# A change to a kernel

A Trainium2 kernel in Tile. Each change is traced through the code before it is run; then its result is given, and at the end why.

## The inputs

From the reference program:

~~~python
D_MODEL = 1024
BATCH = 1
SEQ = 128
DEPTH = 2
DEC_BATCH = 1
DEC_SEQ = 256
PAST_LEN = 128
GRID_W = 64
NA_HEADS = 8
NA_DH = 64
NA_ROWS = 8
NA_COLS = 16
NA_QCOL_BLOCK = 16
NA_KCOL_BLOCK = 32
DIFF_HEADS = 4
DIFF_DH = 64
RET_HEADS = 8
RET_DH = 64
RET_CHUNK = 128
LRU_WIDTH = 512
LRU_BLOCKS = 8
LRU_CONV = 4
LRU_C = 8.0
N_BRANCH = 4
BRANCH_W = 512
D_FF = 4 * D_MODEL
ROPE_BASE = 10000.0
QUERY_BLOCK = 128
EPS = 1e-6
NEG_INF = -1e30
NA_W = NA_HEADS * NA_DH
DIFF_QK_W = 2 * DIFF_HEADS * DIFF_DH
DIFF_V_W = DIFF_HEADS * 2 * DIFF_DH
RET_W = RET_HEADS * RET_DH
IN_WIDTHS = (NA_W, NA_W, NA_W, DIFF_QK_W, DIFF_QK_W, DIFF_V_W, RET_W, RET_W, RET_W, RET_W, LRU_WIDTH, LRU_WIDTH, N_BRANCH * D_MODEL)
IN_WIDTH = sum(IN_WIDTHS)
kernel_name = "hybrid_flow_backbone_ctx_prefix_step"
~~~

The reference program's inputs, by name, type and shape:

~~~text
x_prompt: float32 [1, 128, 1024]
x_sample: float32 [1, 256, 1024]
cache_na_k: float32 [1, 2, 8, 128, 64]
cache_na_v: float32 [1, 2, 8, 128, 64]
cache_diff_k: float32 [1, 2, 2, 4, 128, 64]
cache_diff_v: float32 [1, 2, 4, 128, 128]
state_ret_fwd: float32 [1, 2, 8, 64, 64]
state_ret_bwd: float32 [1, 2, 8, 64, 64]
state_lru_fwd: float32 [1, 2, 512]
state_lru_bwd: float32 [1, 2, 512]
c: float32 [1, 1024]
c_ctx: float32 [1024]
ada_w: float32 [2, 1024, 6144]
ada_b: float32 [2, 6144]
norm_mix_pre: float32 [2, 1024]
norm_mix_post: float32 [2, 1024]
norm_ffn_pre: float32 [2, 1024]
norm_ffn_post: float32 [2, 1024]
w_in: float32 [2, 1024, 10240]
na_rpb: float32 [2, 8, 15, 31]
diff_lq1: float32 [2, 64]
diff_lk1: float32 [2, 64]
diff_lq2: float32 [2, 64]
diff_lk2: float32 [2, 64]
diff_norm: float32 [2, 128]
ret_theta_fwd: float32 [2, 8]
ret_theta_bwd: float32 [2, 8]
ret_norm: float32 [2, 512]
lru_conv_w: float32 [2, 4, 512]
lru_conv_b: float32 [2, 512]
lru_wa_fwd: float32 [2, 8, 64, 64]
lru_ba_fwd: float32 [2, 512]
lru_wx_fwd: float32 [2, 8, 64, 64]
lru_bx_fwd: float32 [2, 512]
lru_lam_fwd: float32 [2, 512]
lru_wa_bwd: float32 [2, 8, 64, 64]
lru_ba_bwd: float32 [2, 512]
lru_wx_bwd: float32 [2, 8, 64, 64]
lru_bx_bwd: float32 [2, 512]
lru_lam_bwd: float32 [2, 512]
w_branch: float32 [2, 4, 512, 1024]
w_out: float32 [2, 1024, 1024]
mlp_w1: float32 [2, 1024, 4096]
mlp_w2: float32 [2, 4096, 1024]
~~~

## The kernel

This version passes the check below. Parts that the changes do not touch are left out, as marked.

~~~python
import math
from contextlib import ExitStack
import numpy as np
import concourse.bass as bass
import concourse.tile as tile
from concourse import mybir
from concourse._compat import with_exitstack
F32 = mybir.dt.float32
F32R = mybir.dt.float32r
AF = mybir.ActivationFunctionType
ALU = mybir.AluOpType
PSUM = bass.MemoryType.PSUM
DRAM = bass.MemoryType.DRAM
DEPTH = 2
D = 1024
KT = D // 128
NTOK = 384
# ... lines 18 to 21 left out
R_MIX, R_FFN, R_CB, R_CW, R_BAF, R_BXF, R_LF, R_BAB, R_BXB, R_LB, R_SF, R_SB, R_RN, R_DN, R_END = (
# ... lines 23 to 49 left out
class Clock:
    HOP = dict(PE=0.1, ACT=0.14, DVE=0.2, POOL=0.06, SP=0.0)
    def __init__(self):
        self.eng = dict(PE=0.0, ACT=0.0, DVE=0.0, POOL=0.0, SP=0.0, Q=0.0, DMA=0.0)
        self.read = {}
        self.ready, self.used, self.slots, self.by, self.free_at, self.parts = {}, {}, {}, {}, {}, {}
    def alloc(self, t, tag, bufs):
        live = self.slots.setdefault(tag, [])
# ... lines 58 to 76 left out
    def at(self, needs):
        return max((x if isinstance(x, float) else self.when(x, "") for x in needs), default=0.0)
# ... lines 79 to 82 left out
    def note(self, eng, cost, outs, ins, dma=0.0):
# ... lines 84 to 93 left out
        self.eng[eng] = e
# ... lines 95 to 114 left out
        self.clock, self.raw, self.key = clock, raw, key
# ... lines 116 to 149 left out
            return n / 600 * (aps[0].shape[0] / 128 if "tile_position" in k else 1)
# ... lines 151 to 156 left out
def run(gen):
    for _ in gen:
        pass
@with_exitstack
def hybrid_flow_kernel(ctx: ExitStack, tc: tile.TileContext, I, O):
    nc = tc.nc
    cp = ctx.enter_context(tc.tile_pool(name="cp", bufs=1))
    wp = ctx.enter_context(tc.tile_pool(name="wp", bufs=1))
    sp = ctx.enter_context(tc.tile_pool(name="sp", bufs=1))
    ps = ctx.enter_context(tc.tile_pool(name="ps", bufs=1, space=PSUM))
    dp = ctx.enter_context(tc.tile_pool(name="dp", bufs=1, space=DRAM))
    ctx.enter_context(tc.manual_schedule())
    clock = Clock()
    ACT, DVE, POOL = (Engine(clock, e, k) for e, k in ((nc.scalar, "ACT"), (nc.vector, "DVE"), (nc.gpsimd, "POOL")))
    PE, SP = Engine(clock, nc.tensor, "PE"), Engine(clock, nc.sync, "SP")
    act, dve, pool, mm = ACT.activation, DVE, POOL, PE.matmul
    BUFS = {"raw": 2, "wh": 3, "wl": 3}
    def wtile(shape, dt, tag):
        return clock.alloc(wp.tile(shape, dt, tag=tag, name=tag, bufs=BUFS[tag]), tag, BUFS[tag])
    def stile(shape, tag, bufs, dt=F32):
        return clock.alloc(sp.tile(shape, dt, tag=tag, name=tag, bufs=bufs), tag, bufs)
# ... lines 178 to 181 left out
    def half():
        return stile([128, 512], "half", 6)
    def big():
        return stile([128, 1024], "big", 4)
    def small(n, tag="small", bufs=24):
        return stile([128, n], tag, bufs)
    NB = dict(y=6, mm=2)
    def bank(tag="y"):
        return clock.alloc(ps.tile([128, 512], F32, tag=tag, name=tag, bufs=NB[tag]), tag, NB[tag])
# ... lines 191 to 199 left out
    def load_x_tile(l, t):
        x = big()
        SP.dma_start(x, x_src(l, t))
        return x
    ada0 = []
    for t, tag, n in ((wp, "raw", 2), (wp, "raw", 2), (sp, "hh", 1), (sp, "hl", 1)):
        ada0.append(clock.alloc(t.tile([128, 3072 if t is sp else 2048], F32, tag=tag, name=tag, bufs=n), tag, n))
    ada0 = [b[:, c:c + 1024] for b in ada0 for c in range(0, b.shape[1], 1024)]
    def load_ada0(h, k):
        src = I["ada_w"][0, k * 128:(k + 1) * 128, 0:2048].rearrange("p (c h x) -> p h c x", c=2, h=2)[:, h]
        if h and 4 <= k < 7:
            b = [stile([128, 512], "v", 6) for _ in range(2)]
            for c in range(2):
                SP.dma_start(b[c], src[:, c])
            return b
        if h:
            b = stile([128, 1024], "sbd", 1) if k == 7 else wtile([128, 1024], F32, "wh" if k < 2 else "wl")
        else:
            b = ada0[k]
        SP.dma_start(b.rearrange("p (c x) -> p c x", c=2), src)
        return [b[:, 0:512], b[:, 512:1024]]
    def stage_mix_row(eng, r, l):
        eng.dma_start(r[R_MIX:R_MIX + 8], I["norm_mix_pre"][l].rearrange("(r c) -> r c", c=128))
    ada0_cols = [[load_ada0(0, 0)], []]
    ACT.dma_start(rp[0:8], I["c_ctx"].rearrange("(r c) -> r c", c=128))
    ACT.dma_start(rp[8:16], I["c"].rearrange("o (r c) -> (o r) c", c=128))
    ACT.dma_start(ident, I["const"][:, C_ID:C_ID + 128])
    ada0_cols[0].extend(load_ada0(0, k) for k in range(1, 4))
    X = [load_x_tile(0, 0)]
    ada0_cols[0].extend(load_ada0(0, k) for k in range(4, KT))
    rows0 = big()
    br0, R0 = rows0[:, 0:512], rows0[:, 512:1024]
    dve.memset(rows0, 0.0)
    stage_mix_row(POOL, row0, 0)
    for c in range(2):
        src = I["ada_b"][0, c * 1024:(c + 1) * 1024].rearrange("(h u x) -> u h x", h=2, u=2)
        for q in range(2):
            r = 64 * c + q
            POOL.dma_start(br0[r:r + 33:32].rearrange("u (h x) -> u h x", h=2), src)
    def transpose(out, in_, n=128):
        PE.transpose(out, in_, ident[0:n, 0:n])
    condT = cp.tile([128, KT, 32], F32, name="condT")
    dve.memset(condT, 0.0)
    acc0, pt = bank("mm"), bank("mm")
    transpose(pt[:, 0:16], rp[0:16], 16)
    th = small(16)
    act(th, pt[:, 0:16], AF.Tanh, scale=0.5)
# ... lines 247 to 252 stand in the diff
        v = small(n)
        dve.tensor_scalar(v, ss, 1.0 / width, EPS, op0=ALU.mult, op1=ALU.add)
        r = small(n)
        pool.tensor_tensor(r, v, mhalf[:, 0:n], op=ALU.pow)
        return r
    xscr = dp.tile([NTOK, D], F32, name="xscr")
    gscr = {(l, g): dp.tile([2, D], F32, name=f"gscr{l}{g}") for l in range(DEPTH) for g in (1, 2)}
    def stage_rows(l):
        r = rowt[l] = tmp()[0:R_END, 0:128] if l else row0
        for i, (n, row, cnt) in enumerate((("norm_ffn_pre", R_FFN, 8), ("lru_conv_b", R_CB, 4),
                            ("lru_conv_w", R_CW, 16), ("lru_ba_fwd", R_BAF, 4), ("lru_bx_fwd", R_BXF, 4),
# ... lines 264 to 266 left out
            s = I[n]
            s = s[0, l] if n.startswith("state") else s[l]
# ... lines 269 to 272 left out
            (SP if l else POOL).dma_start(r[row:row + cnt], s)
            if i % 2:
                yield
        if l:
            stage_mix_row(SP, r, l)
    rowt = {0: row0}
    def turn_rows(l, p, a=0, b=R_END):
        r, pp = rowt[l], pps[l]
        transpose(p[:, 0:b], r[0:b], b)
        act(pp[:, a:b], p[:, a:b], AF.Copy)
        e = min(b, 16)
        dve.tensor_scalar(pp[:, a:e], pp[:, a:e], math.sqrt(D), None, op0=ALU.mult)
    def stage_params():
# ... lines 286 to 289 left out
        for d, n in enumerate(("ret_theta_fwd", "ret_theta_bwd")):
            s = I[n]
            yield
            SP.dma_start(thv[:, :, d], bass.AP(tensor=s.tensor, offset=s.offset, ap=[[0, 128], [8, 2], [1, 8]]))
        dl = half().rearrange("p (i l c) -> p i l c", i=4, l=2)
        for i, n in enumerate(("diff_lq1", "diff_lk1", "diff_lq2", "diff_lk2")):
            s = I[n]
# ... lines 297 to 335 left out
        for c in (-0.25, 1.0 / 3.0, -0.5, 1.0):
            dve.tensor_mul(po, po, y)
            dve.tensor_scalar(po, po, c, None, op0=ALU.add)
# ... lines 339 to 341 left out
        lp = cp.tile([128, 48], F32, name="lp")
# ... lines 343 to 348 left out
        for l in range(DEPTH):
            for c in range(2):
                dve.tensor_mul(junk, dl[:, 2 * c, l], dl[:, 2 * c + 1, l])
                dve.tensor_reduce(e2[:, 2 * l + c:2 * l + c + 1], junk, mybir.AxisListType.X, ALU.add)
        pool.tensor_tensor(e2, ec[:, 0:4], e2, op=ALU.pow)
        yield (e2,)
        for l in range(DEPTH):
            pp = pps[l]
            li = 0.8 - 0.6 * math.exp(-0.3 * l)
            nlam = cp.tile([128, 1], F32, name=f"nlam{l}")
            dve.tensor_sub(nlam, e2[:, 2 * l + 1:2 * l + 2], e2[:, 2 * l:2 * l + 1])
            dve.tensor_scalar(nlam, nlam, -li, None, op0=ALU.add)
            hb = cp.tile([128, 24], F32, name=f"hb{l}")
            dve.tensor_scalar(hb, pp[:, R_BAF:R_BAF + 24], 0.5, None, op0=ALU.mult)
            dn = cp.tile([128, 1], F32, name=f"dn{l}")
            dve.tensor_scalar(dn, pp[:, R_DN:R_DN + 1], 1.0 - li, None, op0=ALU.mult)
            rn = cp.tile([128, 4], F32, name=f"rn{l}")
            dve.tensor_scalar(rn, pp[:, R_RN:R_RN + 4], 0.5, None, op0=ALU.mult)
            lg = lp[:, 16 * l:16 * l + 16].rearrange("p (d h) -> p d h", d=2)
            lgc = cp.tile([128, 2, 4], F32, name=f"lgc{l}")
            dve.tensor_copy(lgc[0:64], lg[0:64, :, 0::2])
            dve.tensor_copy(lgc[64:128], lg[64:128, :, 1::2])
            nlb = cp.tile([128, 8], F32, name=f"nlb{l}")
            dve.tensor_scalar(nlb, lg[:, 1], -1.0, None, op0=ALU.mult)
            zt = cp.tile([128, 8, 2], F32, name=f"zt{l}")
            for d, col in enumerate((C_ZF, C_ZB)):
                dve.tensor_scalar(zt[:, :, d], lg[:, d], cst[:, col:col + 1], None, op0=ALU.mult)
            act(zt, zt, AF.Exp)
            LP[l].update(nlam=nlam, hb=hb, dn=dn, rn=rn, lg=lg, nlb=nlb, lgc=lgc, zt=zt,
                         kl=lp[:, 32 + 8 * l:40 + 8 * l].rearrange("p (d j) -> p d j", d=2))
            yield
    loads = []
# ... lines 381 to 390 stand in the diff
            ld["pieces"].append(dict(load=ld, sl=sl, dims=dims, fn=fn, pre=pre, op=None, whole=False, home=None, late=False))
        loads.append(ld)
    def issue_loads(n):
        while state["load"] < min(n, len(loads)):
            i = state["load"]
            if i >= BUFS["raw"] and loads[i - BUFS["raw"]]["left"]:
                break
            ld = loads[i]
            raw = wtile([128, 2048], F32, "raw")
            ld["raw"] = ld["view"](raw)
            SP.dma_start(ld["raw"], ld["src"])
            state["load"] += 1
    def split(hi, lo, s, idle=None):
        t, n = clock.eng, _size(s)
        if t["DVE"] + n / 1920 + n / 960 < t["ACT"] + n / 1200:
# ... lines 406 to 408 left out
        r = clock.at((hi,))
        if idle is not None and max(t["POOL"], r) + 0.1 + n / 470 + idle < max(t["DVE"], r) + 0.07 + n / 960:
            pool.tensor_tensor(lo, s, hi, op=ALU.subtract)
        else:
            dve.tensor_sub(lo, s, hi)
# ... lines 414 to 417 left out
    def home_bia():
        b = [stile([128, 640], "bia", 4, F32R)[:, 0:512] for _ in range(4)]
        return b[0:2], b[2:4]
    def home_sbd():
        return [[b[:, 0:512], b[:, 512:1024]] for b in (stile([128, 1024], "sbd", 1, F32R), stile([128, 1024], "big", 4, F32R))]
    def home_256(tags):
        def home():
            return [[stile([128, 392], t, n, F32R)[:, 0:256] for _ in range(4)] for t, n in tags]
        return home
    HOMES = [None, home_256((("setA_q", 4), ("setA_k", 4))), home_256((("setB_x", 4), ("setB_g", 4))),
             home_256((("acc", 8), ("acc", 8)))]
    def mark_first(pieces):
        for i, pc in enumerate(pieces):
            pc["home"], pc["late"] = HOMES[i], i > 0
    def ahead(i):
# ... lines 433 to 439 stand in the diff
            p = stream[state["split"]]
            ld = p["load"]
            if ld["raw"] is None:
                issue_loads(state["load"] + 1)
                if ld["raw"] is None:
                    break
            if p["sl"] is not None:
                s = p["sl"](ld["raw"])
                if p["home"]:
                    hi, lo = p["home"]()
                    for n in range(len(hi)):
                        split(hi[n], lo[n], half_of(s, n))
                else:
                    hi = p["dims"](wtile([128, 1024], F32R, "wh"))
                    lo = p["dims"](wtile([128, 1024], F32R, "wl"))
                    split(hi, lo, s, POOL_WHOLE)
                p["op"] = (hi, lo)
                ld["left"] -= 1
            state["split"] += 1
        issue_loads(len(loads))
    def prepare_steps(i, n, when):
        for j in range(i, n):
            pc = stream[j]
            ld = pc["load"]
            if state["split"] < j:
                yield lambda: None if state["split"] < j else 0.0
            issue_loads(len(loads))
            if not pc["home"]:
                yield lambda: None if not when() or state["split"] < j else clock.at((ld["raw"],))
                prepare(j)
                continue
            yield (ld["raw"],)
            hi, lo = pc["home"]()
            for n in range(len(hi)):
                split(hi[n], lo[n], half_of(pc["sl"](ld["raw"]), n), POOL_SMALL)
                yield (ld["raw"],)
            pc["op"] = (hi, lo)
            ld["left"] -= 1
            state["split"] += 1
    def later(gen, tag, cap=(0, 0)):
        task = dict(gen=gen, tag=tag, cap=cap, need=())
        if cap == (0, 0):
            active.append(task)
        else:
            queue.append(task)
    def advance(task):
        r = next(task["gen"], "end")
        if r == "end":
            active.remove(task)
        else:
            task["need"] = r or ()
# ... lines 491 to 507 stand in the diff
            if max(clock.eng["DVE"], clock.eng["ACT"]) > now + BACKLOG or clock.free("y", 6, 2) > now or state["held"] > 4:
                return
            need = task["need"]
            if need() if callable(need) else clock.at(need) <= now:
                advance(task)
    def drain_side(tag):
        while any(t["tag"] == tag for t in queue + active):
            admit()
            for task in list(active):
                if not callable(task["need"]) or task["need"]():
                    advance(task)
    def run_stream():
        stream.extend(p for ld in loads for p in ld["pieces"])
        whole_loads.extend(p for p in stream if p["sl"] is None)
        i = 0
        while i < len(stream):
            p = stream[i]
            if i:
                prepare(ahead(i))
            if p["pre"]:
                p["pre"]()
            poll()
            n = 1
# ... lines 531 to 538 stand in the diff
            for j in range(i, i + n):
                stream[j]["op"] = None
            i += n
    def greedy(gens, rush=()):
        rush = dict(rush)
        def at(g, need):
            t = need() if callable(need) else clock.at(need)
            return math.inf if t is None else max(t - rush.get(g, 0.0), now)
        todo = [[g, next(g)] for g in gens]
        while todo:
            now = min(clock.eng["ACT"], clock.eng["DVE"])
            c = min(todo, key=lambda c: at(*c))
            r = next(c[0], "end")
            if r == "end":
# ... lines 553 to 555 left out
    def tail_products(f, ops, done):
        for t in range(3):
# ... lines 558 to 560 left out
            for s, n in order:
                f(s, t, n, *ops[s])
                yield (clock.eng["PE"],)
                if s == 3:
                    done.append((t, n))
    def products(i, order, rd, f):
        for s, h in order:
            def need():
                if len(rd) <= h or stream[i + s]["op"] is None:
                    return None
                hi, lo = stream[i + s]["op"]
                return max(rd[h], clock.eng["PE"], clock.at((lo[-1] if isinstance(lo, list) else lo,)))
            yield need
            f(s, *stream[i + s]["op"])
    def hl_tiles():
        t = (stile([128, KT, NTOK], "hh", 1, F32R), stile([128, KT, NTOK], "hl", 1, F32R))
        clock.parts.update((x.name, KT) for x in t)
# ... lines 578 to 580 left out
    def square(v, s):
        if v.space == PSUM or clock.eng["ACT"] < clock.eng["DVE"]:
            act(stile([128, 512], "vctx", 1), v, AF.Square, accum_out=s)
# ... lines 584 to 590 left out
    def post_norm(x, t, y, G, done):
# ... lines 592 to 602 left out
        dve.tensor_mul(d[1], y[1], G[q][1])
        yield (r,)
        for n in range(2):
            xs = halves(x)[n]
            dve.scalar_tensor_tensor(xs, d[n], r, xs, op0=ALU.mult, op1=ALU.add)
    def pre_norm_a(x, tag, out, banks=None):
# ... lines 609 to 615 left out
        xn = [half() for _ in range(2)]
        dve.tensor_scalar(xn[0], x[:, 0:512], r, None, op0=ALU.mult)
        act(xn[1], x[:, 512:1024], AF.Copy, scale=r)
        for n in range(2):
            yield (xn[n],)
            out.append(banks[n] if banks else bank(tag))
            for j in range(4):
                transpose(out[n][:, j * 128:(j + 1) * 128], xn[n][:, j * 128:(j + 1) * 128])
    def pre_norm_b(t, H, AB, ps_, rd):
        q = min(t, 1)
        hh, hl = H
        dst = slice(t * 128, (t + 1) * 128)
        for n in range(2):
            p = ps_[n]
            yield lambda n=n, p=p: clock.at((p, AB[n][0])) if n < len(AB) else None
            A, B = AB[n]
            hf = half()
            on_act = clock.eng["ACT"] < clock.eng["DVE"]
            for j in range(4):
                k = n * 4 + j
                s = slice(j * 128, (j + 1) * 128)
                if on_act:
                    act(hf[:, s], p[:, s], AF.Identity, scale=A[:, k, q:q + 1], bias=B[:, k, q:q + 1])
                else:
                    dve.tensor_scalar(hf[:, s], p[:, s], A[:, k, q:q + 1], B[:, k, q:q + 1], op0=ALU.mult, op1=ALU.add)
            hv = hf.rearrange("p (j c) -> p j c", j=4)
            yield (hf,)
            split(hh[:, n * 4:n * 4 + 4, dst], hl[:, n * 4:n * 4 + 4, dst], hv)
            rd.append(clock.at((hl,)))
    def pre_norm(x, t, H, AB, tag, rd):
# ... lines 646 to 705 stand in the diff
    def gain_tiles(l, g):
        G = []
        for q in range(2):
            G.append([stile([128, 512], "v", 6) for _ in range(2)])
            for n in range(2):
                s = gscr[l, g][q:q + 1, n * 512:(n + 1) * 512]
                SP.dma_start(G[q][n], s.to_broadcast([128, 512]))
        return G
    def triple(p, pairs):
        n = len(pairs)
        for i, (ah, al, bh, bl) in enumerate(pairs):
# ... lines 717 to 721 left out
    def add_proj_cm(l, c0, n, H, evac, pre=None):
        def piece(i):
            def fn(hi, lo):
                p = bank("mm")[:, 0:NTOK]
                hh, hl = H()
                yield from triple(p, [(hi[:, k], lo[:, k], hh[:, k], hl[:, k]) for k in range(KT)])
                evac(i, p)
            return fn
        for i in range(0, n, 2):
            src = I["w_in"][l][:, c0 + i * 128:c0 + i * 128 + 256].rearrange("(k p) c -> p k c", p=128)
            add_load(src, lambda raw: raw.rearrange("p (k c) -> p k c", k=KT),
                     [((lambda v, s=s: v[:, :, s * 128:(s + 1) * 128]),
                       (lambda t: t.rearrange("p (k c) -> p k c", k=KT)),
                       piece(i + s), pre if i + s == 0 else None) for s in range(2)])
    def add_proj_tm(l, c0, H, evac, first=False):
        st = {}
        def part(i, t, hi, lo):
            hh, hl = H()
            if i == 0:
                st[t] = bank()
                state["held"] += 1
            tk = slice(t * 128, (t + 1) * 128)
            p = st[t][:, (i % 2) * 256:(i % 2) * 256 + 256] if first else st[t]
            n, k0 = (4, (i // 2) * 4) if first else (2, i * 2)
            for kk in range(n):
                k = k0 + kk
                wh, wl = half_of(hi, kk), half_of(lo, kk)
                mm(p, hh[:, k, tk], wh, start=i + kk == 0, stop=False)
# ... lines 750 to 754 left out
        def piece(kq):
            def fn(hi, lo):
                for t in range(3):
                    part(kq, t, hi, lo)
                    yield
            return fn
        for khalf in range(2):
            src = I["w_in"][l][khalf * 512:(khalf + 1) * 512, c0:c0 + 512].rearrange("(k p) c -> p k c", p=128)
# ... lines 763 to 773 left out
    def add_layer(l):
        S = {}
        P = lambda k: LP[l][k]
# ... lines 777 to 861 left out
        def diff_head(h):
            pr, rb = h // 2, 64 * (h % 2)
# ... lines 864 to 867 left out
            at = big()
            atv = at[:, 0:768].rearrange("p (b t c) -> p b t c", b=3, t=2)
            def combine(er):
                (e0, s0), (e1, s1) = er
                yield (s0, s1)
                r0, r1 = inverse(s0), inverse(s1)
# ... lines 874 to 948 left out
            return stile([128, 392], "acc", 8)
# ... lines 950 to 958 left out
            dve.tensor_scalar(xd[:, 0:NL], xp[:, 0:NL], cw(0), P("pp")[:, R_CB + j:R_CB + j + 1], op0=ALU.mult, op1=ALU.add)
# ... lines 960 to 990 left out
        def lru_tile(j):
# ... lines 992 to 1028 left out
            for d in range(2):
# ... lines 1030 to 1032 left out
                st = P("pp")[:, (R_SF, R_SB)[d] + j:(R_SF, R_SB)[d] + j + 1]
# ... lines 1034 to 1057 left out
        def rg_evac(j, p):
# ... lines 1059 to 1064 left out
            if j == 0:
                S["sbd"] = stile([128, 1024], "sbd", 1)
                pool.memset(S["sbd"], 0.0)
                sbd = S["sbd"].rearrange("p (d j c) -> p d j c", d=2, j=4)
# ... lines 1069 to 1085 left out
        def ret_pair(j):
# ... lines 1087 to 1128 left out
            sbd = S["sbd"].rearrange("p (d j c) -> p d j c", d=2, j=4)
# ... lines 1130 to 1196 left out
        def na_pair(j):
# ... lines 1198 to 1255 left out
            p = bank()
# ... lines 1257 to 1261 left out
            o = bank()[:, 0:384]
            vs = [S["nv"][1], S["nv"][2], vc]
            hsl = [slice((2 * j + hh) * 64, (2 * j + hh) * 64 + 64) for hh in range(2)]
            for hh in range(2):
                mm(o[64 * hh:64 * hh + 64, 0:128], S["nv"][0][:, hsl[hh]], pts[hh][:, 768:896],
                   start=True, stop=True, tile_position=(0, 64 * hh))
            for b in range(3):
                for hh in range(2):
                    mm(o[64 * hh:64 * hh + 64, 128:384], vs[b][:, hsl[hh]], ptv[hh][:, b].rearrange("p t c -> p (t c)"),
                       start=b == 0, stop=b == 2, tile_position=(0, 64 * hh))
# ... lines 1272 to 1275 left out
        acc, th = {}, {}
        def gate_evac(i, p):
            t = stile([128, NTOK], "th", 4)
            act(t, p, AF.Tanh, scale=0.5)
            th[i] = t
        def split_m(d):
            mh, ml = S["M"]
            act(mh[:, d], acc[d], AF.Copy, scale=0.5)
            dve.scalar_tensor_tensor(ml[:, d], acc[d], 0.5, mh[:, d], op0=ALU.mult, op1=ALU.subtract)
        def add_gate_branch(bi, ykey, first, last):
            Y = {}
            def split_y(j):
                yh, yl = stile([128, NTOK], "yh", 4, F32R), stile([128, NTOK], "yl", 4, F32R)
                split(yh, yl, S[ykey][j])
                Y["h"].append(yh)
                Y["l"].append(yl)
            def split_task():
                Y["h"], Y["l"] = [], []
                yield lambda: S["yfree"]
                S["yfree"] = False
                for j in range(4):
                    yield lambda: S[ykey][j] is not None
                    split_y(j)
# ... lines 1299 to 1308 stand in the diff
                        d = 2 * dd + s
                        p = bank("mm")[:, 0:NTOK]
                        c = slice(s * 128, (s + 1) * 128)
                        yield from triple(p, [(hi[:, k, c], lo[:, k, c], Y["h"][k], Y["l"][k]) for k in range(4)])
                        if first:
                            acc[d] = atile()[:, 0:NTOK]
                            dve.scalar_tensor_tensor(acc[d], th[d], 1.0, p, op0=ALU.add, op1=ALU.mult)
                        else:
                            t = th[d]
                            dve.scalar_tensor_tensor(t, t, 1.0, p, op0=ALU.add, op1=ALU.mult)
                            (dve if last else pool).tensor_tensor(acc[d], acc[d], t, op=ALU.add)
                    if dd == 3:
                        S["yfree"] = True
                    if last and dd == 2:
                        S["M"] = hl_tiles()
                    if last and dd >= 2:
                        for d in range(4) if dd == 2 else range(4, 8):
                            split_m(d)
                return fn
            for dq in range(2):
                add_proj_cm(l, 6144 + bi * 1024 + dq * 512, 4, H, lambda i, p, dq=dq: gate_evac(dq * 4 + i, p))
                src = I["w_branch"][l, bi][:, dq * 512:(dq + 1) * 512].rearrange("(k p) c -> p k c", p=128)
                add_load(src, lambda raw: raw.rearrange("p (k c) -> p k c", k=4),
                         [((lambda v, s=s: v[:, :, s * 256:(s + 1) * 256]),
                           (lambda t: t.rearrange("p (k c) -> p k c", k=4)),
                           piece(dq * 2 + s), need_y if dq + s == 0 else None) for s in range(2)])
            S["split_" + ykey] = split_task
        def out_mm(k, t, hi, lo, banks=(0, 1)):
            mh, ml = S["M"]
            tk = slice(t * 128, (t + 1) * 128)
            for n in banks:
                p, wh, wl = S["y"][t][n], half_of(hi, n), half_of(lo, n)
                mm(p, mh[:, k, tk], wh, start=k == 0, stop=False)
                mm(p, ml[:, k, tk], wh, start=False, stop=False)
                mm(p, mh[:, k, tk], wl, start=False, stop=k == KT - 1)
        def add_out():
            def piece(k):
                def fn(hi, lo):
                    if k == 0:
                        S["y"] = [[bank() for _ in range(2)] for _ in range(3)]
                    for t in range(3):
                        out_mm(k, t, hi, lo)
                        yield
                return fn
            for k in range(0, KT, 2):
                src = I["w_out"][l][k * 128:(k + 2) * 128].rearrange("(k p) c -> p k c", p=128)
# ... lines 1355 to 1360 left out
        def out_tail(i):
            prepare(i + 4)
            ops = [stream[i + s]["op"] for s in range(4)]
            done = []
            S["H2"] = S["M"]
            rd = [[], [], []]
            def rows_(t):
                yield from post_norm(S["X"][t], t, S["y"][t], S["G"], done)
                yield from pre_norm(S["X"][t], t, S["H2"], (S["A2"], S["B2"]), "y", rd[t])
            def ups(t):
                hh, hl = S["H2"]
                tk = slice(t * 128, (t + 1) * 128)
                p = []
                def part(s, hi, lo):
                    if not p:
                        p.append(bank("mm"))
                    c = slice((s // 2) * 256, (s // 2) * 256 + 256)
                    for kk in range(4):
                        k = (s % 2) * 4 + kk
                        wh, wl = half_of(hi, kk), half_of(lo, kk)
                        mm(p[0][:, c], hh[:, k, tk], wh, start=s + kk == 0, stop=False)
                        mm(p[0][:, c], hl[:, k, tk], wh, start=False, stop=False)
                        mm(p[0][:, c], hh[:, k, tk], wl, start=False, stop=s == 3 and kk == 3)
                yield from products(i + 4, ((0, 0), (2, 0), (1, 1), (3, 1)), rd[t], part)
                p = p[0]
                yield (p,)
                r = half()
# ... lines 1388 to 1393 left out
            def turn(t, r, tag):
                yield (r,)
                p = bank(tag)
# ... lines 1397 to 1399 left out
                if t < 2:
                    sh, sl = (stile([128, 640], "bia", 4, F32R)[:, 0:512] for _ in range(2))
                else:
                    b = stile([128, 1024], "sbd", 1, F32R)
                    sh, sl = b[:, 0:512], b[:, 512:1024]
                act(sh, p, AF.Copy)
                dve.tensor_sub(sl, p, sh)
                for f in range(4):
                    s_[f, t] = (sh[:, f * 128:(f + 1) * 128], sl[:, f * 128:(f + 1) * 128])
            tail = tail_products(lambda s, t, n, hi, lo: out_mm(KT - 4 + s, t, hi, lo, (n,)), ops, done)
# ... lines 1410 to 1416 stand in the diff
        def up_mm(p, tk, hi, lo):
            hh, hl = S["H2"]
            yield from triple(p[:, tk], [(hi[:, k], lo[:, k], hh[:, k, tk], hl[:, k, tk]) for k in range(KT)])
        def up_evac(f, p):
            p = p[:, 0:NTOK]
            r = tmp()[:, 0:NTOK]
            act(r, p, AF.Relu)
            dve.tensor_mul(r, r, p)
            sh = stile([128, NTOK], "yh", 4, F32R)
            sl = stile([128, NTOK], "yl", 4, F32R)
            act(sh, r, AF.Copy)
            dve.tensor_sub(sl, r, sh)
            for t in range(3):
                s_[f, t] = (sh[:, t * 128:(t + 1) * 128], sl[:, t * 128:(t + 1) * 128])
        def down_mm(f, t, hi, lo, banks=(0, 1)):
            sh, sl = s_[f, t]
            for n in banks:
                p, wh, wl = S["z"][t][n], half_of(hi, n), half_of(lo, n)
                mm(p, sh, wh, start=f == 0, stop=False)
                mm(p, sl, wh, start=False, stop=False)
                mm(p, sh, wl, start=False, stop=f == 31)
        def add_mlp():
            def up(f):
                def fn(hi, lo):
                    p = bank("mm")
                    yield from up_mm(p, slice(0, NTOK), hi, lo)
                    up_evac(f, p)
                return fn
            def down(f):
                def fn(hi, lo):
                    for t in range(3):
                        down_mm(f, t, hi, lo)
                        yield
                return fn
            def w1(f):
                src = I["mlp_w1"][l][:, f * 128:f * 128 + 256].rearrange("(k p) c -> p k c", p=128)
                add_load(src, lambda raw: raw.rearrange("p (k c) -> p k c", k=KT),
                         [((lambda v, s=s: v[:, :, s * 128:(s + 1) * 128]),
                           (lambda t: t.rearrange("p (k c) -> p k c", k=KT)), up(f + s), None) for s in range(2)])
            def w2(f, pre=None):
                src = I["mlp_w2"][l][f * 128:f * 128 + 256].rearrange("(k p) c -> p k c", p=128)
                add_load(src, lambda raw: raw.rearrange("p (k c) -> p k c", k=2),
                         [((lambda v, s=s: v[:, s]), (lambda t: t), down(f + s), None if s else pre) for s in range(2)])
            n = len(loads)
            for f in (0, 2):
                w1(f)
            mark_first(loads[n]["pieces"] + loads[n + 1]["pieces"])
            for ld in loads[n:]:
                for s, pc in enumerate(ld["pieces"]):
                    pc["sl"] = lambda v, s=s: v[:, 4 * s:4 * s + 4]
                    pc["dims"] = lambda t: t.rearrange("p (k c) -> p k c", k=4)
            w1(4)
            w2(0, lambda: drain_side("turn"))
            w2(2)
            for f in range(6, 30, 2):
                w1(f)
                w2(f - 2)
            w1(30)
            for f in (28, 30):
                w2(f)
            tail = loads[-2]["pieces"][0]
# ... lines 1478 to 1483 stand in the diff
            tail = tail_products(lambda s, t, n, hi, lo: down_mm(28 + s, t, hi, lo, (n,)), ops, done)
            nxt = layers[l + 1] if l + 1 < DEPTH else None
            if nxt is None:
                def out(t):
                    yield from post_norm(S["X"][t], t, S["z"][t], S["G2"], done)
                    dst = O["y_p"][0] if t == 0 else O["y_s"][0, (t - 1) * 128:t * 128]
                    SP.dma_start(dst, S["X"][t])
                greedy([tail] + [out(t) for t in range(3)])
                return 4
            H = nxt["S"]["H"] = hl_tiles()
            nxt["S"]["hst"] = stile([128, 8], "hst", 2)
            A, B = mix_cols(l + 1)
            rd = [[], [], []]
            def rows_(t):
                yield from post_norm(S["X"][t], t, S["z"][t], S["G2"], done)
                SP.dma_start(xscr[t * 128:(t + 1) * 128], S["X"][t])
# ... lines 1500 to 1514 left out
        add_gate_branch(1, "yB", True, False)
        add_proj_cm(l, col(6), 4, H, rq_evac)
        add_proj_cm(l, col(7), 4, H, rk_evac)
        add_gate_branch(3, "yD", False, False)
        add_proj_tm(l, col(2), H, v_evac("nv", O["na_v"][0, l], 8))
        add_proj_cm(l, col(0), 4, H, nq_evac)
        add_proj_cm(l, col(1), 4, H, nk_evac)
        add_gate_branch(2, "yC", False, False)
        add_gate_branch(0, "yA", False, True)
        add_out()
# ... lines 1525 to 1563 stand in the diff
    S0["hst"] = stile([128, 8], "hst", 2)
    def mod_product(h, k):
        hs = slice(h * 256, (h + 1) * 256)
        for c in range(2):
            for u in range(2):
                g = 32 * (2 * c + u)
                mm(acc0[g:g + 32, hs], condT[:, k], ada0_cols[h][k][c][:, u * 256:(u + 1) * 256],
                   start=k == 0, stop=k == KT - 1, tile_position=(0, g))
    def modulation(h, k0):
        hs = slice(h * 256, (h + 1) * 256)
        for k in range(k0, KT):
            t = clock.at(ada0_cols[h][k])
            yield lambda: 0.0 if clock.eng["PE"] > t else t
            mod_product(h, k)
        yield (clock.at((acc0,)),)
        dve.tensor_add(R0[:, hs], acc0[:, hs], br0[:, hs])
        yield (clock.at((R0,)),)
        for j in range(2):
            js = slice((2 * h + j) * 128, (2 * h + j + 1) * 128)
            transpose(pt[:, js], R0[:, js])
        yield (clock.at((pt,)),)
        pv = pt[:, hs].rearrange("p (j c u q) -> p c u j q", j=2, c=2, u=2)
        for c in range(2):
            dve.tensor_copy(mod0[:, 2 * c + h].rearrange("p (u j) q -> p u j q", u=2), pv[:, c, :, :, 0:2])
        for q in range(2):
            dve.scalar_tensor_tensor(A0[:, 4 * h:4 * h + 4, q], mod0[:, 2 + h, :, q], 1.0,
                                     pps[0][:, R_MIX + 4 * h:R_MIX + 4 * h + 4], op0=ALU.add, op1=ALU.mult)
        if h == 0:
            S0["H"] = hl_tiles()
        AB.append((A0, mod0[:, 0:2].rearrange("p g j q -> p (g j) q")))
    def start(i):
        for k in range(4):
            mod_product(0, k)
        turn_rows(0, pt, 0, 8)
        issue_loads(1)
        X.extend([load_x_tile(0, 1)])
        ada0_cols[1].extend(load_ada0(1, k) for k in range(2))
        X.extend([load_x_tile(0, 2)])
        ada0_cols[1].extend(load_ada0(1, k) for k in range(2, KT))
        issue_loads(2)
        SP.dma_start(cst, I["const"][:, 0:C_END])
        rd, turned = [[], [], []], [[], [], []]
        first = layers[0]["first"]
        banks = [bank() for _ in range(6)]
        def rows_(t):
            yield from pre_norm_a(X[t], None, turned[t], banks[t::3])
            yield lambda: 0.0 if AB else None
            yield from pre_norm_b(t, S0["H"], AB, turned[t], rd[t])
        def down(t):
            yield lambda: 0.0 if AB else None
            yield from first(i, t, rd[t])
        def rest():
            yield lambda: 0.0 if all(len(b) == 2 for b in turned) else None
            run(stage_rows(0))
        greedy([modulation(0, 4), modulation(1, 0), rows_(0), down(0), prepare_steps(i, i + 4, lambda: True), rows_(1), down(1),
                rows_(2), down(2), rest(), prepare_steps(i + 4, i + 6, lambda: len(rd[2]) == 2)])
        turn_rows(0, pt, 8)
        later(stage_params(), "yB")
        return 4
# ... lines 1623 to 1625 left out
    drain_side("out")
# ... lines 1627 to 1652 left out
~~~

## The check

Each version is built for the chip and then run in the instruction-level simulator with its race detector on. The run must end, and the outputs must be finite and agree with the reference within bounds. A version can fail by a data race, a semaphore race, a deadlock, NaN or inf, wrong values, a read of memory that it has not written, or a refusal by the build. The simulator fills memory that was never written with NaN and refuses most reads of bytes that still belong to an earlier tile. Tile gives a tile its slot at its first write; tiles of one tag take their slots in the order in which the code first writes them, while other ready work may be reordered; a deadlock over slots is found when the kernel is built. The race detector takes semaphore waits and drains, with what follows from them, as order. Queue order serves between TensorE's matmuls and transposes, except in the row-tile case below; on another engine it does not order a compute instruction's write after an earlier compute instruction's read, whatever the distance. It also counts as data races, when nothing orders them, two engines on one PSUM bank and 32-partition quadrant, reads included; two matmuls from different row tiles of one tiling mode into one bank and quadrant; and two Pool instructions in which different Q7 cores both read or both write the same 16 partitions, the cores being counted from each operand's start partition. A wait on an engine's compute instruction covers its earlier compute instructions. Most reads of SBUF or PSUM bytes last written under another tensor's name are refused, padding included.

## Change 1, to the kernel above

~~~diff
--- before.py
+++ after.py
@@ -247,6 +247,8 @@
     dve.tensor_scalar(th, th, 0.5, 0.5, op0=ALU.mult, op1=ALU.add)
     dve.tensor_mul(condT[:, :, 0:2].rearrange("p k q -> p q k"),
                    th.rearrange("p (q k) -> p q k", q=2), pt[:, 0:16].rearrange("p (q k) -> p q k", q=2))
+    ones = cp.tile([128, 32], F32, name="ones")
+    pool.memset(ones, 1.0)
     mhalf = cp.tile([128, 8], F32, name="mhalf")
     pool.memset(mhalf, -0.5)
     def rstd_(ss, n, width):
@@ -381,10 +383,11 @@
     state = dict(load=0, split=0, held=0)
     LA = 2
     queue, active, stream, whole_loads = [], [], [], []
-    LIMIT = (8, 4)
+    LIMIT = (8, 2)
     POOL_SMALL, POOL_WHOLE = 0.5, 1.75
     RUSH = (0.3, 0.0, 0.0)
     BACKLOG = 2.25
+    WHOLE_AHEAD = 0.25
     def add_load(src, view, pieces):
         ld = dict(src=src, view=view, pieces=[], raw=None, left=len(pieces))
         for sl, dims, fn, pre in pieces:
@@ -433,7 +436,7 @@
         n = LA
         while i + 1 < len(stream) and not stream[i + 1]["late"] and (n or stream[i + 1]["home"]):
             i += 1
-            n -= stream[i]["home"] is None
+            n -= stream[i]["home"] is None and stream[i]["sl"] is not None
         return i
     def prepare(i):
         while state["split"] <= min(i, len(stream) - 1):
@@ -491,17 +494,20 @@
     def admit():
         while queue and all(sum(t["cap"][i] for t in active) + queue[0]["cap"][i] <= LIMIT[i] for i in range(2)):
             active.append(queue.pop(0))
-    def unsplit(p):
-        run(p["fn"](p["load"]["raw"]))
-        p["load"]["left"] -= 1
-        whole_loads.pop(0)
-        issue_loads(len(loads))
+    def unsplit():
+        p = whole_loads[0]
+        if p["op"] is None:
+            p["op"] = p["fn"](p["load"]["raw"])
+        if next(p["op"], "end") == "end":
+            p["load"]["left"] -= 1
+            whole_loads.pop(0)
+            issue_loads(len(loads))
     def poll():
         while whole_loads:
             raw = whole_loads[0]["load"]["raw"]
-            if raw is None or clock.at((raw,)) > clock.eng["PE"]:
+            if raw is None or max(clock.at((raw,)), clock.eng["DVE"]) > clock.eng["PE"] + WHOLE_AHEAD:
                 break
-            unsplit(whole_loads[0])
+            unsplit()
         admit()
         for task in list(active):
             now = clock.eng["PE"]
@@ -531,8 +537,8 @@
             if p["whole"]:
                 n = p["fn"](i)
             elif p["sl"] is None:
-                if whole_loads and whole_loads[0] is p:
-                    unsplit(p)
+                while whole_loads and whole_loads[0] is p:
+                    unsplit()
             else:
                 for _ in p["fn"](*p["op"]):
                     poll()
@@ -646,60 +652,64 @@
         out = []
         yield from pre_norm_a(x, tag, out)
         yield from pre_norm_b(t, H, (AB, AB), out, rd)
-    def add_ada(l, g, done):
+    def add_ada(l, part, tags, ps_tag):
+        g = {2: 1, 5: 2}.get(part)
         st = {}
-        def start():
+        def finish():
+            acc = st["acc"]
             br, pr = half(), half() if g else None
             dve.memset(br, 0.0)
             if g:
                 dve.memset(pr, 1.0)
             for q in range(2):
-                POOL.dma_start(br[q::32], I["ada_b"][l, g * 2048:(g + 1) * 2048].rearrange("(g c) -> g c", g=4))
+                POOL.dma_start(br[32 * q::64], I["ada_b"][l, part * 1024:part * 1024 + 1024].rearrange("(u c) -> u c", u=2))
                 if g:
-                    gain = I["norm_mix_post" if g == 1 else "norm_ffn_post"][l].rearrange("(g c) -> g c", g=2)
-                    r0 = 0 if g == 1 else 64
-                    POOL.dma_start(pr[r0 + q:r0 + q + 33:32], gain)
-            st["br"], st["pr"] = br, pr
-        def piece(k):
+                    gain = I["norm_mix_post" if g == 1 else "norm_ffn_post"][l].rearrange("(u c) -> u c", u=2)
+                    POOL.dma_start(pr[32 * q::64], gain)
+            yield (*acc, br)
+            p = bank(ps_tag)
+            for u in range(2):
+                for q in range(2):
+                    r = 64 * u + 32 * q
+                    mm(p[r:r + 32], ones, acc[q][:, u * 512:(u + 1) * 512], start=True, stop=True, tile_position=(0, r))
+            R = half()
+            dve.tensor_add(R, p, br)
+            if g:
+                dve.scalar_tensor_tensor(R, R, math.sqrt(D), pr, op0=ALU.mult, op1=ALU.mult)
+                for q in range(2):
+                    SP.dma_start(gscr[l, g][q].rearrange("(u c) -> u c", u=2), R[32 * q::64])
+                if g == 2:
+                    layers[l]["S"]["G2"] = gain_tiles(l, 2)
+                return
+            yield (R,)
+            p = bank(ps_tag)
+            for j in range(4):
+                transpose(p[:, j * 128:(j + 1) * 128], R[:, j * 128:(j + 1) * 128])
+            mod = MOD[l, part] = stile([128, KT, 2], "mod", 6)
+            for u in range(2):
+                dve.tensor_copy(mod[:, 4 * u:4 * u + 4], p.rearrange("p (j g) -> p j g", j=4)[:, :, 64 * u:64 * u + 33:32])
+        def piece(i):
             def fn(raw):
-                yield
-                if k == 0:
-                    state["held"] += 1
-                    st["acc"] = bank()
-                if k == KT - 3:
-                    start()
-                for c in range(4):
-                    mm(st["acc"][32 * c:32 * c + 32], condT[:, k], raw[:, c * 512:(c + 1) * 512],
-                       start=k == 0, stop=k == KT - 1, tile_position=(0, 32 * c))
-                if k == KT - 1:
-                    R = half()
-                    dve.tensor_add(R, st["acc"], st["br"])
-                    state["held"] -= 1
-                    if g:
-                        gr = slice(0, 64) if g == 1 else slice(64, 128)
-                        dve.scalar_tensor_tensor(R[gr], R[gr], math.sqrt(D), st["pr"][gr], op0=ALU.mult, op1=ALU.mult)
-                    def finish():
-                        yield (R,)
-                        p = bank()
-                        for j in range(4):
-                            transpose(p[:, j * 128:(j + 1) * 128], R[:, j * 128:(j + 1) * 128])
-                        mod = stile([128, 4, 4, 2], "mod", 4)
-                        pv = p.rearrange("p (j g q) -> p g j q", j=4, g=4)
-                        for c in range(4):
-                            dve.tensor_copy(mod[:, c], pv[:, c, :, 0:2])
-                        if g:
-                            for q in range(2):
-                                r0 = gr.start + q
-                                SP.dma_start(gscr[l, g][q].rearrange("(n c) -> n c", n=2), R[r0:r0 + 33:32])
-                        done(mod)
+                if i == 0:
+                    drain_side("ada")
+                    st["acc"] = [stile([128, 1024], *t) for t in tags]
+                for kk in range(2):
+                    k = 2 * i + kk
+                    for q in range(2):
+                        acc, c = st["acc"][q], condT[:, k, q:q + 1]
+                        if k == 0:
+                            dve.tensor_scalar(acc, raw[:, kk], c, None, op0=ALU.mult)
+                        else:
+                            dve.scalar_tensor_tensor(acc, raw[:, kk], c, acc, op0=ALU.mult, op1=ALU.add)
+                        yield
+                if i == 3:
                     later(finish(), "ada")
             return fn
-        for k in range(KT):
-            src = I["ada_w"][l, k * 128:(k + 1) * 128, g * 2048:(g + 1) * 2048]
-            add_load(src, lambda raw: raw, [(None, None, piece(k), None)])
-    def scale_cols(mod, c0, pp, row):
+        for i in range(KT // 2):
+            src = I["ada_w"][l, i * 256:(i + 1) * 256, part * 1024:(part + 1) * 1024].rearrange("(k p) c -> p k c", p=128)
+            add_load(src, lambda raw: raw.rearrange("p (k c) -> p k c", k=2), [(None, None, piece(i), None)])
+    def scale_cols(sc, pp, row):
         A = stile([128, KT, 2], "A", 2)
-        sc = mod[:, c0:c0 + 2].rearrange("p g j q -> p (g j) q")
         for q in range(2):
             dve.scalar_tensor_tensor(A[:, :, q], sc[:, :, q], 1.0, pp[:, row:row + 8], op0=ALU.add, op1=ALU.mult)
         return A
@@ -1299,10 +1309,10 @@
             def need_y():
                 drain_side(ykey)
                 if last:
+                    drain_side("ada")
                     S["X"] = [load_x_tile(l, t) for t in range(3)]
                     S["G"] = gain_tiles(l, 1)
-                    S["A2"] = scale_cols(G[(l, 2)], 0, pps[l], R_FFN)
-                    S["B2"] = G[(l, 1)][:, 2:4].rearrange("p g j q -> p (g j) q")
+                    S["A2"], S["B2"] = scale_cols(MOD[l, 4], pps[l], R_FFN), MOD[l, 3]
             def piece(dd):
                 def fn(hi, lo):
                     for s in range(2):
@@ -1410,7 +1420,6 @@
             r = [rows_(t) for t in range(3)]
             greedy([tail, r[0], ups(0), prepare_steps(i + 5, i + 8, None), r[1], ups(1), r[2], ups(2),
                     prepare_steps(i + 8, i + 10, lambda: len(rd[2]) == 2)], zip(r, RUSH))
-            S["G2"] = gain_tiles(l, 2)
             S["z"] = [[bank() for _ in range(2)] for _ in range(3)]
             return 8
         s_ = {}
@@ -1478,6 +1487,7 @@
             tail["home"], loads[-2]["pieces"][1]["home"] = home_bia, home_sbd
             tail["whole"], tail["fn"] = True, mlp_tail
         def mlp_tail(i):
+            drain_side("ada")
             prepare(i + 4)
             ops = [stream[i + s]["op"] for s in range(4) if i + s < len(stream)]
             done = []
@@ -1525,39 +1535,36 @@
         n_mixer = len(loads)
         add_mlp()
         return dict(S=S, first=first, n_mixer=n_mixer)
-    G = {}
+    MOD = {}
     layers = []
     pps = [cp.tile([128, R_END], F32, name=f"pp{l}") for l in range(DEPTH)]
     LP = [dict(pp=pp) for pp in pps]
     def mix_cols(l):
-        mod = G[(l, 0)]
-        return scale_cols(mod, 2, pps[l], R_MIX), mod[:, 0:2].rearrange("p g j q -> p (g j) q")
-    def ada(l, g):
-        def done(mod):
-            G[(l, g)] = mod
-        return add_ada(l, g, done)
+        return scale_cols(MOD[l, 1], pps[l], R_MIX), MOD[l, 0]
     def take(f, *a):
         n = len(loads)
         r = f(*a)
         out = loads[n:]
         del loads[n:]
         return r, out
+    def spread(body, ad, lo, hi):
+        n = len(ad)
+        out = []
+        for i, ld in enumerate(body):
+            out.append(ld)
+            while i >= lo and ad and (n - len(ad)) * (hi - lo) <= (i - lo) * n:
+                out.append(ad.pop(0))
+        assert not ad
+        return out
+    BIG2, BIG_SBD = (("big", 4), ("big", 4)), (("big", 4), ("sbd", 1))
     for l in range(DEPTH):
-        ad = []
-        for ll, g in ((l, 1), (l, 2), (l + 1, 0)):
-            if ll < DEPTH:
-                ad += take(ada, ll, g)[1]
+        ad = [ld for part in (2, 3, 4) for ld in take(add_ada, l, part, BIG2, "y")[1]]
+        ad2 = [ld for ll, part in ((l, 5), (l + 1, 0), (l + 1, 1)) if ll < DEPTH for ld in take(add_ada, ll, part, BIG_SBD, "mm")[1]]
         lay, body = take(add_layer, l)
-        lay["n_mixer"] -= len(loads)
+        n = lay["n_mixer"] - len(loads)
         layers.append(lay)
-        lo, hi = 2, lay["n_mixer"] - 6
-        n = len(ad)
-        for i, ld in enumerate(body):
-            loads.append(ld)
-            while i >= lo and ad and (n - len(ad)) * (hi - lo) <= (i - lo) * n:
-                loads.append(ad.pop(0))
-        assert not ad
-    mod0 = G[(0, 0)] = stile([128, 4, 4, 2], "mod", 4)
+        loads.extend(spread(body[:n], ad, 2, n - 8) + spread(body[n:], ad2, 7, len(body) - n - 6))
+    mod0 = stile([128, 4, 4, 2], "mod0", 1)
     A0 = stile([128, KT, 2], "A", 2)
     AB = []
     S0 = layers[0]["S"]
~~~

### Trace

1. Hunks in order.
- `ones`, an SBUF tile of [128,32] F32, is set by Pool.
- `LIMIT` becomes (8, 2) and `WHOLE_AHEAD` is new.
- `ahead` no longer counts whole pieces.
- `unsplit` takes one step of a generator kept in `p["op"]`; `poll` and `run_stream` follow.
- `add_ada` works per part of 1024 columns. Two [128,1024] accumulators sit in tags `big`/`big` or `big`/`sbd`. One finish uses a bank of `y` or `mm`, and `mod` becomes [128,8,2] with 6 slots.
- `scale_cols`, `need_y` and `mix_cols` read `MOD`; `gain_tiles(l, 2)` moves into the finish; `mlp_tail` drains "ada".
- `spread` places the loads, and `mod0` gets its own tag.

2. Is the arithmetic the same? `raw[:, kk]` is [128,1024] with k = 2i+kk, and `condT[:, k, q:q+1]` is a [128,1] F32 scalar. At k=0 `tensor_scalar` writes all of acc, so no unwritten bytes are read. k=1..7 add in place on the same access pattern, and all inputs start at partition 0. `ones` then sums the partitions: lhsT [128,32], rhs [128,512], output rows r..r+31 with r = 64u+32q, so r = 0, 64, 32, 96. N=512 F32 fills exactly one bank. Each of the four writes has `start=True` in its own quadrant; the Trainium skill's PSUM page limits the clear to the written quadrants. All use row tile 0. The product is legal and complete.

3. Do bias and gain rows line up? `br[32 * q::64]` names rows 32q and 32q+64, which are u=0 and u=1, matching r. `pr` uses the same rows over a memset of 1.0. The other rows of `br` are zero, so `R` is finite everywhere. `gscr[l, g][q]` as (u c) receives rows 32q and 32q+64, so columns 0..511 and 512..1023 stay in order.

4. Columns after the transpose: the slice `64 * u:64 * u + 33:32` gives 64u and 64u+32, so q=0 and 1. `mod[:, 4u+j]` covers column u*512+j*128. Shapes are [128,4,2] on both sides, and u=0,1 fill all eight k.

5. Part numbers. The old G(l,1) rows 0..63 were the gate (part 2), and G(l,1)[:,2:4] was B2 (part 3). G(l,2)[:,0:2] was A2 (part 4), and the rest of it was the second gate (part 5). `{2: 1, 5: 2}` and `MOD[l, 4]`, `MOD[l, 3]` agree. `mix_cols` used 2:4 for scale, now part 1, and 0:2, now part 0. The values agree.

6. Slots of `mod`: parts 3 and 4 of layer 0, parts 0 and 1 of layer 1, parts 3 and 4 of layer 1 make six tiles for six slots, and no slot is reused. `mod0` keeps its own [128,4,4,2] shape, which `modulation` indexes as before. SBUF growth is a few hundred bytes at most.

7. Placement in the mixer. Three parts give 12 loads with lo=2, hi=n-8. Load k goes after the first body index at or above 2+k(n-10)/12. The last, k=11, lies below n-8 for this long mixer. Branch 0 is six loads (n-10..n-5) and `add_out` four, so its first `w_branch` load is n-8, where `need_y` runs. All accumulations precede it, and `drain_side("ada")` runs before `load_x_tile`. Three X tiles in `big` therefore find both accumulators already read, and `MOD[l, 4]` exists.

8. `big` inside the mixer: four slots, two for acc. The side tasks' second cap appears to count these, and `LIMIT` leaves two. Could a task ask for more than 2 and never be admitted, making `drain_side` spin? The `later` calls for the heads and pairs are left out, so that stays unseen; the printed `diff_head` takes one `at`.

9. Placement in the MLP. The body has 3+2+24+1+2 = 32 loads, so hi=26 and lo=7. First trip: i=7 pops one (0 <= 0), then 19 <= 0 stops. Last for layer 0: k=11 needs 209 <= 12(i-7), so i=25. Layer 1 has four loads, the last at i=22. `big` holds three X plus one acc, exactly four. `sbd` is held by `turn` for t=2, read by down f=0..3 at loads 3 and 4. Can `poll` start the ada load early? Its raw needs load 6 split, which happens while the stream is near load 5, so those reads are already written in code.

10. Is `home_sbd`, which takes `sbd` and `big`, allocated before acc of the last part is read? Let T be the tail piece. At T-3, `ahead` passes T-2 and T-1 (n=0), then takes T and T+1, since both have a home and `late` is False. The drain in `mlp_tail` only comes at T. So the finish must be written by T-4; pieces T-8 to T-4 come after its last load. It enters `active` at once, and those pieces offer many polls. A w1 piece alone costs about 24*384/2400 = 3.8 µs on the PE clock, while DVE has a split, an evacuation and little else, so the `BACKLOG` test should pass. `clock.free` is left out; z banks used in the past should read as free. This closes by timing of the clock model rather than by a drain, so some risk stays.

11. Banks. In the MLP the finish uses `mm` (2), and a suspended up piece holds one. Each finish bank is written and read by DVE in one step, with no yield between, so two suffice. The six z banks in `y` are untouched. In the mixer the finish needs one `y` bank at a time. `drain_side("ada")` may now run from `poll` with `held` at 3, and it advances other active tasks without the `free` test. Only a few turns are needed, but how many banks those tasks keep open is in left-out lines.

12. Generators. `unsplit` keeps its generator in `p["op"]`; the final step decrements `left` and pops. `run_stream` loops until p is gone, so no later piece sees a half-built acc. `prepare` past an ada load breaks when raw is None and is retried. `drain_side` is called from `unsplit`, before `poll` walks `active`, so no generator re-enters itself.

13. `G2`: part 5's finish writes `gscr` and then reads it through `gain_tiles`; both are Tile-tracked accesses to one DRAM tile. Its four `v` tiles come after `G`'s use in `out_tail`. In layer 0 the next part drains it, in layer 1 `mlp_tail` does, before `post_norm` reads it. `ones` is written before the stream and read only there.

14. Weighing: values, quadrants and first writes all close. The riskiest new access is the `sbd`/`big` accumulator of part (1,1) against `home_sbd` at T-3. It is closed by the polls after load 25, not by the drain line. A slot deadlock is the leading failure, there or through step 11; neither is shown by printed lines. The forecast is a pass.

Verdict before the run: it passes the check (chance of passing: 71 in 100).

### Result

The version passed the check.

## Why change 1 passed

A near version deadlocked:

~~~text
DeadlockException: Deadlock detected!
Tile big_6822 (needed by I-6824, InstTensorScalarPtr from kernel.py::119) is waiting for a slot of tag 'big' (without tag= or offset=, a tile's tag is its name) of pool 'sp' (bufs=4); all of that tag's slots are held by big_5137, big_5139, big_5141, big_6312.
Tile raw_6830 (needed by I-6831, InstDMACopy from kernel.py::119) is waiting for a slot of tag 'raw' (without tag= or offset=, a tile's tag is its name) of pool 'wp' (bufs=2); all of that tag's slots are held by raw_6702, raw_6828.
If the tiles on a line above must be live at the same time, raise bufs= for their tag or give some of them another tag.
[cut]
~~~

From that version to this one:

~~~diff
--- before.py
+++ after.py
@@ -653,5 +653,5 @@
         yield from pre_norm_a(x, tag, out)
         yield from pre_norm_b(t, H, (AB, AB), out, rd)
-    def add_ada(l, part, tags):
+    def add_ada(l, part, tags, ps_tag):
         g = {2: 1, 5: 2}.get(part)
         st = {}
@@ -668,5 +668,5 @@
                     POOL.dma_start(pr[32 * q::64], gain)
             yield (*acc, br)
-            p = bank()
+            p = bank(ps_tag)
             for u in range(2):
                 for q in range(2):
@@ -683,5 +683,5 @@
                 return
             yield (R,)
-            p = bank()
+            p = bank(ps_tag)
             for j in range(4):
                 transpose(p[:, j * 128:(j + 1) * 128], R[:, j * 128:(j + 1) * 128])
@@ -692,4 +692,5 @@
             def fn(raw):
                 if i == 0:
+                    drain_side("ada")
                     st["acc"] = [stile([128, 1024], *t) for t in tags]
                 for kk in range(2):
@@ -1558,6 +1559,6 @@
     BIG2, BIG_SBD = (("big", 4), ("big", 4)), (("big", 4), ("sbd", 1))
     for l in range(DEPTH):
-        ad = [ld for part in (2, 3, 4) for ld in take(add_ada, l, part, BIG2)[1]]
-        ad2 = [ld for ll, part in ((l, 5), (l + 1, 0), (l + 1, 1)) if ll < DEPTH for ld in take(add_ada, ll, part, BIG_SBD)[1]]
+        ad = [ld for part in (2, 3, 4) for ld in take(add_ada, l, part, BIG2, "y")[1]]
+        ad2 = [ld for ll, part in ((l, 5), (l + 1, 0), (l + 1, 1)) if ll < DEPTH for ld in take(add_ada, ll, part, BIG_SBD, "mm")[1]]
         lay, body = take(add_layer, l)
         n = lay["n_mixer"] - len(loads)
~~~

The tight place is the hand-over of `big` from one `add_ada` part to the next during the MLP. Three `S["X"]` tiles and one accumulator fill all four slots. The old accumulator is released only when `finish` has written `mm(p[r:r + 32], ones, acc[q]...)`. `later(finish(), "ada")` only queues that work, and `poll` may return early, among other tests on `clock.free("y", 6, 2) > now`.

The near version went straight to `st["acc"] = [...]`. Its message fits: `big_6822`, needed by an `InstTensorScalarPtr` (likely the k=0 `dve.tensor_scalar`), waits on `big_5137`, `big_5139`, `big_5141` (likely the X tiles) and `big_6312` (likely the previous accumulator). `raw_6830` waits behind it.

Here `drain_side("ada")` at `i == 0` writes the previous finish before the new accumulators' first writes. A drain alone would not clearly do: the near `bank()` takes tag `y`, whose six slots are `S["z"]` until the MLP ends. `ps_tag="mm"` gives the finish a bank that comes free. The deciding rule, from the check's account of slots and the message, is that a tile needs a free slot at its first write. No run separates the two edits.

On a chip. No chip run of this version is shown, and a pass in the simulator leaves that open.

The trace in hindsight. The forecast was right. Steps 9 and 11 counted the full `big` tag and the need for `mm`; step 13 mentioned that the next part drains the previous one, but only for `G2`. The trace never made that drain the guard of the accumulator slots, which is what the near run shows.

Recounted: 32 MLP loads, last `ada` load after i=25 and i=22, `need_y` at n-8, six `mod` tiles. 

Step 10 guessed that `clock.free` reads z banks as free and that polls suffice; step 8 guessed the second cap; step 11 left open how many banks drained tasks hold. The pass settles that none of these deadlocks the build. By step 10's count the last finish of layer 0 was written by a poll, since `home_sbd` takes `sbd` and `big` at T-3, before the drain in `mlp_tail`; no printed output shows this directly.

To carry over. When a deferred task holds the last read of a tile and the other slots of its tag are all held, check that the task is written before the next first write in that tag, and that the PSUM tag it takes is not wholly held by long-lived accumulators at that point.
